# A change to a kernel

A Trainium2 kernel in raw Bass. Each change is traced through the code before it is run; then its result is given, and at the end why.

## The inputs

From the reference program:

~~~python
D_MODEL = 1024
BATCH = 1
SEQ = 1024
DEPTH = 2
GRID_W = 64
CTX_LEN = 256
HEAD_DIM = 64
GROUP_HEADS = 4
GROUP_WIDTH = GROUP_HEADS * HEAD_DIM
N_MIXERS = 4
MIX_WIDTH = N_MIXERS * GROUP_WIDTH
KV_HEADS = 2
KV_GROUPS = GROUP_HEADS // KV_HEADS
KV_WIDTH = KV_HEADS * HEAD_DIM
GDN_CONV = 3
GDN_CHUNK = 64
HGRN_CHUNK = 16
Q_BLOCK = 128
WINDOW = 128
ROPE_THETA = 10000.0
D_FF = 2816
FFN_CONV = 3
N_MOD = 6
EPS = 1e-6
NEG = -1e30
F32 = jnp.float32
IN_SIZES = (
    3 * GROUP_WIDTH,
    GROUP_WIDTH,
    2 * GROUP_HEADS,
    2 * GROUP_HEADS,
    GROUP_WIDTH,
    2 * KV_WIDTH,
    GROUP_WIDTH,
    2 * KV_WIDTH,
    GROUP_WIDTH,
    2 * GROUP_WIDTH,
    GROUP_WIDTH,
    GROUP_WIDTH,
)
IN_WIDTH = sum(IN_SIZES)
kernel_name = 'hybrid_parallel_heads_dit_block'
_drawn_inputs = setup_inputs
def setup_inputs(seed: int = 0) -> dict:
    key = jax.random.key(seed)
    ks = jax.random.split(key, 25)
    def normal(k, shape, scale):
        return jax.random.normal(k, shape, F32) * scale
    def gain(k, shape):
        return 1.0 + 0.05 * jax.random.normal(k, shape, F32)
    dt = jnp.exp(jax.random.uniform(ks[14], (DEPTH, 2, GROUP_HEADS), F32, math.log(1e-3), math.log(1e-1)))
    return {
        'x': normal(ks[0], (BATCH, SEQ, D_MODEL), 1.0),
        'c': normal(ks[1], (BATCH, D_MODEL), 1.0),
        'ctx': normal(ks[2], (BATCH, CTX_LEN, D_MODEL), 1.0),
        'c_ctx': normal(ks[3], (D_MODEL,), 1.0),
        'ada_w': normal(ks[4], (DEPTH, D_MODEL, N_MOD * D_MODEL), D_MODEL ** -0.5),
        'ada_b': normal(ks[5], (DEPTH, N_MOD * D_MODEL), 0.02),
        'norm_pre_mix': gain(ks[6], (DEPTH, D_MODEL)),
        'norm_post_mix': gain(ks[7], (DEPTH, D_MODEL)),
        'norm_pre_ffn': gain(ks[8], (DEPTH, D_MODEL)),
        'norm_post_ffn': gain(ks[9], (DEPTH, D_MODEL)),
        'w_in': normal(ks[10], (DEPTH, D_MODEL, IN_WIDTH), D_MODEL ** -0.5),
        'w_out': normal(ks[11], (DEPTH, MIX_WIDTH, D_MODEL), MIX_WIDTH ** -0.5),
        'gdn_conv_w': normal(ks[12], (DEPTH, GDN_CONV, 3 * GROUP_WIDTH), GDN_CONV ** -0.5),
        'gdn_a_log': jnp.log(jax.random.uniform(ks[13], (DEPTH, 2, GROUP_HEADS), F32, 1.0, 16.0)),
        'gdn_dt_bias': dt + jnp.log(-jnp.expm1(-dt)),
        'gdn_norm': gain(ks[15], (DEPTH, HEAD_DIM)),
        'attn_q_norm': gain(ks[16], (DEPTH, HEAD_DIM)),
        'attn_k_norm': gain(ks[17], (DEPTH, HEAD_DIM)),
        'swa_sink': normal(ks[18], (DEPTH, GROUP_HEADS), 0.5),
        'hgrn_lb_raw': normal(ks[19], (DEPTH, 2, GROUP_WIDTH), 0.5),
        'hgrn_norm': gain(ks[20], (DEPTH, HEAD_DIM)),
        'ffn_w_up': normal(ks[21], (DEPTH, D_MODEL, 2 * D_FF), D_MODEL ** -0.5),
        'ffn_conv_w': normal(ks[22], (DEPTH, FFN_CONV, 2 * D_FF), FFN_CONV ** -0.5),
        'ffn_conv_b': normal(ks[23], (DEPTH, 2 * D_FF), 0.02),
        'ffn_w_down': normal(ks[24], (DEPTH, D_FF, D_MODEL), D_FF ** -0.5),
    }
def setup_inputs(seed=0):
    import zlib
    import numpy as np
    out = dict(_drawn_inputs(seed))
    spreads = {}
    factors = {'gdn_norm': 2.953,
     'attn_q_norm': 8.0,
     'attn_k_norm': 8.0,
     'swa_sink': 59.076,
     'hgrn_lb_raw': 7.213,
     'hgrn_norm': 2.904,
     'ffn_conv_b': 4.096}
    for name, (base, spread) in spreads.items():
        noise = np.random.default_rng([zlib.crc32(name.encode()), seed]).standard_normal(out[name].shape)
        drawn = base * np.exp(spread * noise) if base else spread * noise
        out[name] = jnp.asarray(drawn.astype(out[name].dtype))
    for name, factor in factors.items():
        out[name] = (out[name] * factor).astype(out[name].dtype)
    return out
~~~

## The kernel

This version passes the check below. Parts that the changes do not touch are left out, as marked.

~~~python
from contextlib import ExitStack
import numpy as np
import concourse.bass as bass
from concourse import mybir
ALU = mybir.AluOpType
ACT = mybir.ActivationFunctionType
F32 = mybir.dt.float32
U32 = mybir.dt.uint32
AX_X = mybir.AxisListType.X
P = 128
D_MODEL = 1024
SEQ = 1024
CTX = 256
T = SEQ + CTX
DEPTH = 2
HD = 64
H = 4
KD = D_MODEL // P
NT = T // P
# ... lines 20 to 25 left out
LEVELS = 7
T_GDN, T_Z, T_BQ, T_BK, T_BV, T_CQ, T_CK, T_CV, T_HQ, T_HF, T_HI, T_HG, T_BETA = (
    0, 6, 8, 10, 11, 12, 14, 15, 16, 18, 22, 24, 26)
N_IN = 27
# ... lines 30 to 35 left out
V_GCONV = V_POST_FFN + KD
# ... lines 37 to 44 left out
V_LB = V_DTB + 1
V_SINK = V_LB + DEPTH * 4
NV = V_SINK + H
C_IDENT = 0
C_ONES = C_IDENT + P
# ... lines 50 to 59 left out
SEGS = ((0, 512), (512, 512), (1024, 256))
# ... lines 61 to 90 left out
def consume(eng, sem, n=1):
    eng.wait_ge(sem, n)
    eng.sem_inc(sem, -n)
def settle(eng, ins, own):
    ins.then_inc(own, 1)
    consume(eng, own)
def publish(eng, ins, own, *sems):
    settle(eng, ins, own)
    for s in sems:
        eng.sem_inc(s, 1)
class Chip:
# ... lines 102 to 107 left out
    def sb(self, stack, name, shape, dt=F32):
        return stack.enter_context(self.nc.sbuf_tensor(f"{name}_{self.count}", shape, dt))
    def banks(self, stack, name, n):
        return stack.enter_context(self.nc.psum_tensor(f"{name}_{self.count}", [P, n * 512], F32))
    def sem(self, stack, name):
        return stack.enter_context(self.nc.semaphore(f"{name}_{self.count}"))
    def sems(self, stack, name, n):
        return [self.sem(stack, f"{name}{i}") for i in range(n)]
    def const(self, col, n=P):
        return self.consts[:, col:col + n]
    def vec(self, col, n=1):
        return self.vecs[:, col:col + n]
# ... lines 120 to 123 left out
def load_phase(k, a):
    with k.phase() as st:
        loaded, own = k.sem(st, "loaded"), k.sem(st, "own")
        with k.nc.Block() as block:
            @block.sync
            def _(sp):
                sp.dma_start(k.consts[:, :], a["consts"][:, 0:N_MIX]).then_inc(loaded, 16)
# ... lines 131 to 136 left out
def modulation_phase(k, a, layer):
    n_it = N_MOD * D_MODEL // 512
    with k.phase() as st:
        w = k.sb(st, "ada_w", [P, 2, KD, 512])
        ps = [k.banks(st, f"mod_ps{s}", 1) for s in range(2)]
# ... lines 142 to 144 left out
        own = k.sem(st, "own")
        with k.nc.Block() as block:
# ... lines 147 to 165 left out
            def _(dve):
                for s in range(2):
                    dve.sem_inc(w_free[s], 1)
                    dve.sem_inc(ps_free[s], 1)
                consume(dve, vec_in, 16)
                with dve.Fori(0, n_it // 2) as i:
                    for s in range(2):
                        consume(dve, ps_full[s])
                        dve.sem_inc(w_free[s], 1)
                        cols = bass.ds((i * 2 + s) * 4, 4)
# ... lines 176 to 180 left out
                for m, col in ((1, V_PRE_MIX), (4, V_PRE_FFN)):
                    part = k.mods[:, m * KD:(m + 1) * KD, :]
                    settle(dve, dve.tensor_scalar(part, part, 1.0, None, ALU.add), own)
                    settle(dve, dve.tensor_tensor(part, part, widen(k.vec(col, KD), 2), ALU.mult), own)
                for m, col in ((2, V_POST_MIX), (5, V_POST_FFN)):
                    part = k.mods[:, m * KD:(m + 1) * KD, :]
                    settle(dve, dve.tensor_tensor(part, part, widen(k.vec(col, KD), 2), ALU.mult), own)
                lb0, lb1 = k.vec(V_LB, 4), k.vec(V_LB + 4, 4)
# ... lines 189 to 191 left out
                else:
                    settle(dve, dve.tensor_tensor(k.lb[:, 0:4], lb1, lb0, ALU.subtract), own)
                for s in range(2):
                    consume(dve, w_free[s])
        own_a, go, back = k.sem(st, "own_a"), k.sem(st, "go"), k.sem(st, "back")
        with k.nc.Block() as block:
            @block.scalar
            def _(act):
# ... lines 200 to 205 stand in the diff
    return [(0, SEQ, 0)] + ([(SEQ, n, 1)] if n > SEQ else [])
def row_factor(k, st, dve, act_sems, ps, r, n, own, width, eps=EPS):
    settle(dve, dve.tensor_scalar(r[:, 0:n], ps[:, 0:n], 1.0 / width, eps, ALU.mult, ALU.add), own)
    publish(dve, dve.reciprocal(r[:, 0:n], r[:, 0:n]), own, act_sems)
def norm_phase(k, n, m_shift, m_scale, spill=None):
    with k.phase() as st:
        sq = k.sb(st, "sq", [P, 2, T])
        acc = k.sb(st, "acc", [P, T])
        r = k.sb(st, "r", [P, T])
        ps = k.banks(st, "ps", 3)
        sq_full, sq_free = k.sems(st, "sq_full", 2), k.sems(st, "sq_free", 2)
        acc_pe, sum_dve, inv_act, root_dve = (k.sem(st, s) for s in ("acc_pe", "sum_dve", "inv_act", "root_dve"))
        scaled = k.sem(st, "scaled")
        own_a, own_v, spilled = k.sem(st, "own_a"), k.sem(st, "own_v"), k.sem(st, "spilled")
        with k.nc.Block() as block:
            @block.scalar
            def _(act):
# ... lines 223 to 228 left out
                for t in range(KD):
                    consume(act, scaled)
                    for lo, hi, s in token_parts(n):
                        last = act.activation(k.hT[:, t, lo:hi], k.hT[:, t, lo:hi], ACT.Identity,
                                              bias=k.mods[:, m_shift * KD + t, s:s + 1])
                settle(act, last, own_a)
            @block.vector
            def _(dve):
                for t in range(KD):
                    consume(dve, sq_full[t % 2])
                    if t == 0:
                        ins = dve.tensor_copy(acc[:, 0:n], sq[:, 0, 0:n])
                    else:
                        ins = dve.tensor_tensor(acc[:, 0:n], acc[:, 0:n], sq[:, t % 2, 0:n], ALU.add)
# ... lines 243 to 251 left out
                for t in range(KD):
                    for lo, hi, s in token_parts(n):
                        ins = dve.scalar_tensor_tensor(k.hT[:, t, lo:hi], k.xT[:, t, lo:hi],
                                                       k.mods[:, m_scale * KD + t, s:s + 1], r[:, lo:hi],
                                                       ALU.mult, ALU.mult)
                        if hi < n:
                            ins.then_inc(own_v, 1)
                            consume(dve, own_v)
                    ins.then_inc(scaled, 1)
            @block.tensor
            def _(pe):
# ... lines 263 to 266 left out
                mm.then_inc(sum_dve, 1)
# ... lines 268 to 274 left out
        for lo, width in SEGS:
# ... lines 276 to 279 left out
def input_projection_phase(k, a, layer):
    with k.phase() as st:
        w = k.sb(st, "w_in", [P, 2, KD, P])
        out = k.sb(st, "rows", [P, 2, T])
        ps = [k.banks(st, f"ps{s}", 3) for s in range(2)]
        w_full, w_free = k.sems(st, "w_full", 2), k.sems(st, "w_free", 2)
        ps_full, ps_free = k.sems(st, "ps_full", 2), k.sems(st, "ps_free", 2)
        out_free = k.sems(st, "out_free", 2)
        own = k.sem(st, "own")
# ... lines 289 to 292 left out
        def multiply(pe, s):
            consume(pe, w_full[s], 16)
            consume(pe, ps_free[s])
            products(pe, ps[s], w[:, s], k.hT, KD, T).then_inc(ps_full[s], 1)
        def collect(act, s, tile):
            consume(act, ps_full[s])
            act.sem_inc(w_free[s], 1)
            consume(act, out_free[s], 16)
            publish(act, act.activation(out[:, s, :], ps[s][:, 0:T], ACT.Copy), own, ps_free[s])
            act.dma_start(k.rows[tile], out[:, s, :]).then_inc(out_free[s], 16)
        with k.nc.Block() as block:
# ... lines 304 to 316 left out
            def _(act):
                for s in range(2):
                    act.sem_inc(w_free[s], 1)
                    act.sem_inc(ps_free[s], 1)
                    act.sem_inc(out_free[s], 16)
# ... lines 322 to 329 left out
def matmul_into_phase(k, w_dram, n_k, rhs, dest, n, add):
    with k.phase() as st:
        w = k.sb(st, "w", [P, 2, n_k, P])
        ps = [k.banks(st, f"ps{s}", 3) for s in range(2)]
        w_full, w_free = k.sems(st, "w_full", 2), k.sems(st, "w_free", 2)
        ps_full, ps_free = k.sems(st, "ps_full", 2), k.sems(st, "ps_free", 2)
        own = k.sem(st, "own")
        with k.nc.Block() as block:
# ... lines 338 to 344 left out
            def _(pe):
                with pe.Fori(0, KD // 2) as i:
                    for s in range(2):
                        consume(pe, w_full[s], 16)
                        consume(pe, ps_free[s])
                        products(pe, ps[s], w[:, s], rhs, n_k, n).then_inc(ps_full[s], 1)
            @block.vector
            def _(dve):
                for s in range(2):
                    dve.sem_inc(w_free[s], 1)
                    dve.sem_inc(ps_free[s], 1)
                with dve.Fori(0, KD // 2) as i:
                    for s in range(2):
                        consume(dve, ps_full[s])
                        dve.sem_inc(w_free[s], 1)
                        target = dest[:, i * 2 + s, 0:n]
                        if add:
                            ins = dve.tensor_tensor(target, ps[s][:, 0:n], target, ALU.add)
                        else:
                            ins = dve.tensor_copy(target, ps[s][:, 0:n])
# ... lines 365 to 368 left out
def residual_phase(k, y, n, m_gate, reload=None):
    with k.phase() as st:
# ... lines 371 to 373 left out
        ps = k.banks(st, "ps", 3)
        sq_full, sq_free = k.sems(st, "sq_full", 2), k.sems(st, "sq_free", 2)
        acc_pe, sum_dve, inv_act, root_dve = (k.sem(st, s) for s in ("acc_pe", "sum_dve", "inv_act", "root_dve"))
        own_a, own_v, x_in, scaled = (k.sem(st, s) for s in ("own_a", "own_v", "x_in", "scaled"))
        own_p = k.sem(st, "own_p")
        with k.nc.Block() as block:
# ... lines 380 to 388 left out
            def _(dve):
# ... lines 390 to 404 left out
                for t in range(KD):
# ... lines 406 to 411 left out
                    ins.then_inc(scaled, 1)
# ... lines 413 to 421 left out
            def _(pe):
# ... lines 423 to 426 left out
                mm.then_inc(sum_dve, 1)
# ... lines 428 to 436 left out
        self.width, self.factor, self.rope, self.to_tokens = width, factor, rope, to_tokens
def rows_phase(k, jobs, trig=None):
    with k.phase() as st:
# ... lines 440 to 443 left out
        ps = [k.banks(st, f"ps{s}", 3) for s in range(2)]
        ps_rot = k.banks(st, "ps_rot", 2)
        raw_in, raw_free = k.sems(st, "raw_in", 2), k.sems(st, "raw_free", 2)
        centre_dve, taps_act, y_dve, sq_pe, sum_dve, inv_act, root_dve = (
            k.sem(st, s) for s in ("centre_dve", "taps_act", "y_dve", "sq_pe", "sum_dve", "inv_act", "root_dve"))
# ... lines 449 to 451 left out
        with k.nc.Block() as block:
            @block.sync
            def _(sp):
                for j, job in enumerate(jobs):
                    if j >= 2:
                        consume(sp, raw_free[j % 2])
                    sp.dma_start(raw[:, j % 2, :], k.rows[job.tile]).then_inc(raw_in[j % 2], 16)
            @block.scalar
            def _(act):
                for j, job in enumerate(jobs):
# ... lines 462 to 470 left out
                    act.sem_inc(raw_free[s], 1)
# ... lines 472 to 475 left out
                    elif job.rope or job.to_tokens is not None:
                        act.sem_inc(y_dve, 1)
# ... lines 478 to 480 left out
            def _(dve):
                for j, job in enumerate(jobs):
                    s = j % 2
                    if job.taps is not None:
# ... lines 485 to 492 left out
                        dve.sem_inc(taps_act, 1)
# ... lines 494 to 547 left out
        ps = [k.banks(st, f"ps{s}", 3) for s in range(2)]
        z_in = k.sems(st, "z_in", 2)
        o_act, sq_pe, sum_dve, inv_act, root_dve = (
            k.sem(st, s) for s in ("o_act", "sq_pe", "sum_dve", "inv_act", "root_dve"))
# ... lines 552 to 620 left out
def gdn_phase(k, qkv, bg, both):
    with k.phase() as st:
# ... lines 623 to 634 left out
        S = k.sb(st, "S", [P, 2, H, P])
# ... lines 636 to 647 left out
        sem = {n: k.sems(st, n, 2) for n in names}
        own = {e: k.sem(st, f"own_{e}") for e in ("act", "dve", "pool")}
# ... lines 650 to 654 left out
        after = [k.const(C_STR + (1 - d) * P) for d in range(2)]
# ... lines 656 to 661 left out
        with k.nc.Block() as block:
# ... lines 663 to 692 left out
            def _(dve):
# ... lines 694 to 696 left out
                with dve.Fori(0, NT):
# ... lines 698 to 731 left out
                    for d in range(2):
# ... lines 733 to 740 left out
                        dve.sem_inc(sem["state_pe"][d], 1)
# ... lines 742 to 860 left out
def hgrn_rows_phase(k, q, f, kk, v):
    with k.phase() as st:
# ... lines 863 to 867 left out
        with k.nc.Block() as block:
            @block.sync
            def _(sp):
                for j, t in enumerate(tiles):
                    if j >= 2:
                        consume(sp, raw_free[j % 2])
                    sp.dma_start(raw[:, j % 2, :], k.rows[t]).then_inc(raw_in[j % 2], 16)
                for a in range(2):
                    sp.dma_start(v[:, a, :], k.rows[T_HI + a]).then_inc(direct, 16)
# ... lines 877 to 890 left out
            def _(dve):
                for j in range(4):
# ... lines 893 to 895 left out
                    last = dve.tensor_scalar(f[:, j, :], f[:, j, :], one_less, k.lb[:, j:j + 1], ALU.mult, ALU.add)
                settle(dve, last, own_v)
def hgrn_phase(k, q, f, kk, v, both):
    with k.phase() as st:
# ... lines 900 to 902 left out
        tot = [k.sb(st, f"tot{l}", [P, 2, 2 * (P >> l)]) for l in range(LEVELS + 1)]
        attn = k.sb(st, "attn", [P, 2, H, P])
        krt = k.sb(st, "krt", [P, 2, 2, P])
        vt = k.sb(st, "vt", [P, 2, 2, P])
# ... lines 907 to 910 left out
        sem = {n: k.sems(st, n, 2) for n in names}
        own = {e: k.sem(st, f"own_{e}") for e in ("act", "dve", "pool")}
# ... lines 913 to 915 left out
        with k.nc.Block() as block:
            @block.scalar
            def _(act):
                with act.Fori(0, NT) as i:
                    for d in range(2):
                        col = bass.ds(chunk_of(d, i) * P, P)
# ... lines 922 to 927 left out
                    for d in range(2):
                        consume(act, sem["tr_act"][d])
                        act.activation(krt[:, d], two(B[d][0]), ACT.Copy)
                        publish(act, act.activation(vt[:, d], two(B[d][1]), ACT.Copy), own["act"], sem["tok_pe"][d])
# ... lines 932 to 936 left out
            def _(dve):
                dve.memset(attn[:, :, :, :], 0.0)
                settle(dve, dve.memset(state[:, :, :, :], 0.0), own["dve"])
                for d in range(2):
                    dve.sem_inc(sem["state_pe"][d], 1)
                with dve.Fori(0, NT):
                    for l in range(-1, LEVELS):
                        for d in range(2):
                            mask = ident if l < 0 else k.const(C_LVL + (d * LEVELS + l) * P)
                            consume(dve, sem["lv_dve"][d])
                            dve.sem_inc(sem["read_pool"][d], 1)
                            for p in range(2):
                                ins = dve.copy_predicated(attn[:, d, p::2, :], spread(mask, 2).bitcast(U32),
                                                          two(B[d][2 * ((l + 1) % 2) + p]))
                                settle(dve, ins, own["dve"])
                            dve.sem_inc(sem["free1_pe" if l % 2 == 0 else "free0_pe"][d], 1)
                    for d in range(2):
                        dve.sem_inc(sem["attn_pe"][d], 1)
                    for d in range(2):
# ... lines 956 to 962 left out
                        dve.sem_inc(sem["state_pe"][d], 1)
# ... lines 964 to 966 left out
            def _(pool):
                with pool.Fori(0, NT):
# ... lines 969 to 973 left out
                    for l in range(LEVELS):
                        w = 1 << l
                        for d in range(2):
                            late, early = (1, 0) if d == 0 else (0, 1)
                            blocks = tot[l][:, d, :].rearrange("p (n x) -> p n x", x=2)
# ... lines 979 to 988 left out
            def _(pe):
                with pe.Fori(0, NT):
                    for l in range(-1, LEVELS):
                        for d in range(2):
# ... lines 993 to 998 left out
                            for h in range(H):
                                rows, a = slice(HD * (h % 2), HD * (h % 2 + 1)), h // 2
# ... lines 1001 to 1012 left out
                    for d in range(2):
# ... lines 1014 to 1019 left out
                        for h in range(H):
                            a, p = h // 2, h % 2
                            mm = pe.matmul(B[d][2][HD * p:HD * (p + 1), a * P:(a + 1) * P],
                                           vt[:, d, a, HD * p:HD * (p + 1)], attn[:, d, h, :],
                                           start=False, stop=True, skip_group_check=True)
                        mm.then_inc(sem["o_act"][d], 1)
                        for a in range(2):
                            mm = pe.matmul(B[d][3][:, a * P:(a + 1) * P], krt[:, d, a, :], vt[:, d, a, :],
                                           start=True, stop=True)
                        mm.then_inc(sem["su_dve"][d], 1)
def hgrn_group(k):
    with k.phase() as st:
        both = k.sb(st, "both", [P, 2, 2, T])
        with ExitStack() as inner:
            q, v = k.sb(inner, "q", [P, 2, T]), k.sb(inner, "v", [P, 2, T])
            f, kk = k.sb(inner, "f", [P, 4, T]), k.sb(inner, "kk", [P, 4, T])
# ... lines 1036 to 1208 stand in the diff
        with k.nc.Block() as block:
            @block.sync
            def _(sp):
                sp.dma_start(trig[:, :], a["consts"][:, N_MIX:NC]).then_inc(came, 16)
                consume(sp, came, 16)
def attention_groups(k, a, with_ctx):
    with k.phase() as st:
        table = k.sb(st, "trig", [P, NC - N_MIX])
        band, trig = table[:, 0:3 * P], table[:, 3 * P:]
        trig_phase(k, a, table)
        for window, tq, tk, tv, out in ((False, T_BQ, T_BK, T_BV, 2), (True, T_CQ, T_CK, T_CV, 4)):
            with ExitStack() as inner:
                k.count += 1
                q = k.sb(inner, "q", [P, 2, T])
                kT = k.sb(inner, "kT", [P, T])
                vT = k.sb(inner, "vT", [P, T])
                vt = k.sb(inner, "vt", [P, NT, P])
                jobs = [Job(tq, q[:, 0, :], rope=True), Job(tq + 1, q[:, 1, :], rope=True), Job(tk, kT[:, :], rope=True)]
                if not window:
                    for job, col in zip(jobs, (V_QNORM, V_QNORM, V_KNORM)):
# ... lines 1229 to 1235 stand in the diff
        y = k.sb(st, "y", [P, 2, T])
        ps = [k.banks(st, f"ps{s}", 3) for s in range(2)]
        w_full, w_free = k.sems(st, "w_full", 2), k.sems(st, "w_free", 2)
        ps_act, ps_free = k.sems(st, "ps_act", 2), k.sems(st, "ps_free", 2)
        centre_dve, taps_act, gate_pool, y_free = (k.sems(st, s, 2) for s in ("centre_dve", "taps_act", "gate_pool", "y_free"))
        own = {e: k.sem(st, f"own_{e}") for e in ("act", "dve", "pool")}
        parts = conv_parts(n)
        with k.nc.Block() as block:
            @block.sync
            def _(sp):
                with sp.Fori(0, KH) as i:
# ... lines 1247 to 1250 left out
            def _(pe):
                with pe.Fori(0, KH) as i:
                    for s in range(2):
                        consume(pe, w_full[s], 16)
                        consume(pe, ps_free[s])
                        products(pe, ps[s], w[:, s], k.hT, KD, n).then_inc(ps_act[s], 1)
            @block.scalar
            def _(act):
                for s in range(2):
                    act.sem_inc(w_free[s], 1)
                with act.Fori(0, KH) as i:
                    for s in range(2):
                        tile = s * KF + half * KH + i
                        consume(act, ps_act[s])
                        act.sem_inc(w_free[s], 1)
# ... lines 1266 to 1268 left out
                        publish(act, act.activation(y[:, s, 0:n], ps[s][:, 0:n], ACT.Identity,
                                                    scale=k.taps[:, s, 1:2], bias=k.taps[:, s, 3:4]),
# ... lines 1271 to 1276 left out
            def _(dve):
                for s in range(2):
                    dve.sem_inc(ps_free[s], 1)
                with dve.Fori(0, KH) as i:
                    for s in range(2):
# ... lines 1282 to 1289 left out
                        dve.sem_inc(ps_free[s], 1)
                        dve.sem_inc(taps_act[0] if s == 0 else gate_pool[1], 1)
# ... lines 1292 to 1294 left out
            def _(pool):
                for s in range(2):
                    pool.sem_inc(y_free[s], 1)
# ... lines 1298 to 1304 left out
def ffn(k, a, layer, n):
    with k.phase() as st:
        f = k.sb(st, "f", [P, KD, T])
        with ExitStack() as inner:
            g = k.sb(inner, "g", [P, KH, T])
            for half in range(2):
                ffn_up_phase(k, a, layer, half, g, n)
                matmul_into_phase(k, a["w_down"][layer, half], KH, g, f, n, add=half == 1)
        residual_phase(k, f, n, 5)
def store_phase(k, a):
    with k.phase() as st:
        done = k.sem(st, "done")
        with k.nc.Block() as block:
            @block.sync
            def _(sp):
                sp.dma_start(a["out"], k.xT[:, :, 0:SEQ]).then_inc(done, 16)
                consume(sp, done, 16)
def build(nc, a):
    k = Chip(nc)
    with ExitStack() as st:
        k.rows = nc.dram_tensor("rows", (N_IN, P, T), F32).ap()
        k.consts = k.sb(st, "consts", [P, N_MIX])
        k.vecs = k.sb(st, "vecs", [P, NV])
        k.mods = k.sb(st, "mods", [P, N_MOD * KD, 2])
# ... lines 1329 to 1334 stand in the diff
        load_phase(k, a)
        for layer in range(DEPTH):
            with_ctx = layer < DEPTH - 1
            n = T if with_ctx else SEQ
            modulation_phase(k, a, layer)
            norm_phase(k, T, 0, 1)
            input_projection_phase(k, a, layer)
            gdn_group(k)
            attention_groups(k, a, with_ctx)
            hgrn_group(k)
            with ExitStack() as inner:
                k.count += 1
                y = k.sb(inner, "mixed", [P, KD, T])
                matmul_into_phase(k, a["w_out"][layer], KD, k.hT, y, n, add=False)
# ... lines 1349 to 1352 left out
def layouts(x, c, ctx, c_ctx, ada_w, ada_b, norm_pre_mix, norm_post_mix, norm_pre_ffn, norm_post_ffn,
            w_in, w_out, gdn_conv_w, gdn_a_log, gdn_dt_bias, gdn_norm, attn_q_norm, attn_k_norm,
            swa_sink, hgrn_lb_raw, hgrn_norm, ffn_w_up, ffn_conv_w, ffn_conv_b, ffn_w_down):
    def cols(v):
# ... lines 1357 to 1363 left out
    w_in, vecs, ins = np.asarray(w_in), [], []
    for l in range(DEPTH):
# ... lines 1366 to 1370 left out
        last = np.zeros((D_MODEL, P), w.dtype)
        last[:, BETA_ROW:BETA_ROW + 8] = beta
        last[:, G_ROW:G_ROW + 8] = a
        ins.append(tiles(np.concatenate([qkv_z, rest, last], 1), KD))
        v = np.zeros((P, NV), np.float32)
        v[:, V_ADAB:V_ADAB + 48] = cols(ada_b[l])
        for col, vec in ((V_PRE_MIX, norm_pre_mix), (V_POST_MIX, norm_post_mix), (V_PRE_FFN, norm_pre_ffn),
                         (V_POST_FFN, norm_post_ffn)):
            v[:, col:col + KD] = cols(vec[l])
        v[:, V_GCONV:V_GCONV + 18] = cols(gdn_conv_w[l])
        v[:, V_FCONV:V_FCONV + 6 * KF] = cols(ffn_conv_w[l])
        v[:, V_FBIAS:V_FBIAS + 2 * KF] = cols(ffn_conv_b[l])
        for col, vec in ((V_GNORM, gdn_norm), (V_QNORM, attn_q_norm), (V_KNORM, attn_k_norm), (V_HNORM, hgrn_norm)):
            v[:HD, col] = vec[l]
            v[HD:, col] = vec[l]
# ... lines 1386 to 1392 stand in the diff
    out["w_up"] = np.stack([tiles(w, KD) for w in np.asarray(ffn_w_up)])
    out["w_down"] = np.stack([np.stack([tiles(w[h * KH * P:(h + 1) * KH * P], KH) for h in range(2)])
                              for w in np.asarray(ffn_w_down)])
    out["consts"] = constants()
    return {n: np.ascontiguousarray(v) for n, v in out.items()}
def kernel(**inputs):
    import concourse.bacc as bacc
    from concourse.bass_utils import run_bass_kernel_spmd
    nc = bacc.Bacc("TRN2", target_bir_lowering=False, num_devices=1)
    arrays = {f"in_{n}_dram": v for n, v in layouts(**inputs).items()}
    aps = {n[3:-5]: nc.dram_tensor(n, v.shape, mybir.dt.from_np(v.dtype), kind="ExternalInput").ap()
           for n, v in arrays.items()}
    aps["out"] = nc.dram_tensor("out_0_dram", (P, KD, SEQ), F32, kind="ExternalOutput").ap()
# ... lines 1406 to 1409 left out
~~~

## The check

Each version is built for the chip and then run in the instruction-level simulator with its race detector on. The run must end, and the outputs must be finite and agree with the reference within bounds. A version can fail by a data race, a semaphore race, a deadlock, NaN or inf, wrong values, a read of memory that it has not written, or a refusal by the build. The simulator fills memory that was never written with NaN and refuses most reads of bytes that still belong to an earlier tile. The race detector takes semaphore waits and drains, with what follows from them, as order. Queue order serves between TensorE's matmuls and transposes, except in the row-tile case below; on another engine it does not order a compute instruction's write after an earlier compute instruction's read, whatever the distance. It also counts as data races, when nothing orders them, two engines on one PSUM bank and 32-partition quadrant, reads included; two matmuls from different row tiles of one tiling mode into one bank and quadrant; and two Pool instructions in which different Q7 cores both read or both write the same 16 partitions, the cores being counted from each operand's start partition. A wait on an engine's compute instruction covers its earlier compute instructions. Most reads of SBUF or PSUM bytes last written under another tensor's name are refused, padding included.

## Change 1, to the kernel above

~~~diff
--- before.py
+++ after.py
@@ -200,6 +200,7 @@
                 if layer:
                     act.activation(k.lb[:, 4:8], k.lb[:, 0:4], ACT.Sigmoid, scale=-1.0)
                     settle(act, act.activation(k.lb[:, 0:4], k.lb[:, 0:4], ACT.Sigmoid), own_a)
+                act.activation(k.sink[:, :], k.vec(V_SINK, H), ACT.Copy, scale=float(HD ** 0.5))
                 settle(act, act.activation(k.expa[:, :], k.vec(V_ALOG), ACT.Exp), own_a)
                 settle(act, act.activation(k.expa[:, :], k.expa[:, :], ACT.Copy, scale=-1.0), own_a)
 def token_parts(n):
@@ -1036,173 +1037,213 @@
             hgrn_rows_phase(k, q, f, kk, v)
             hgrn_phase(k, q, f, kk, v, both)
         gate_phase(k, both, 6, T_HG, V_HNORM)
-def attention_phase(k, q, kT, vt, oT_tile, window, band, with_ctx):
+def attention_phase(k, q, kT, vt, oT_tile, window, band, sink, with_ctx):
     with k.phase() as st:
         qs = k.sb(st, "qs", [P, 2, P])
-        near = k.sb(st, "near", [P, 3 * P])
+        near = k.sb(st, "near", [P, 2, 3 * P])
         prob = k.sb(st, "prob", [P, 2, T])
         probT = k.sb(st, "probT", [P, 2, NT, P])
         otok = k.sb(st, "otok", [P, 2 * P])
         mx = k.sb(st, "mx", [P, 2, 2])
         tot = k.sb(st, "tot", [P, 2, 2])
         ps = [k.banks(st, f"score{s}", 3) for s in range(2)]
-        pt = [k.banks(st, f"turn{s}", 1) for s in range(2)]
-        q_pe, q_act = k.sem(st, "q_pe"), k.sem(st, "q_act")
-        names = "score_dve mx_act prob_pe sum_dve turn_full turn_free turned_pe out_dve score_free".split()
+        turned_ps = k.banks(st, "turned", 1)
+        out_ps = k.banks(st, "out", 1)
+        q_pe = k.sem(st, "q_pe")
+        names = "score_dve mx_act prob_pe sum_dve turn_full turn_free".split()
         sem = {n: k.sems(st, n, 2) for n in names}
-        otok_pe = k.sem(st, "otok_pe")
+        out_dve, out_free, otok_pe, turn_out, out_taken = (
+            k.sem(st, n) for n in ("out_dve", "out_free", "otok_pe", "turn_out", "out_taken"))
         own = {e: k.sem(st, f"own_{e}") for e in ("act", "dve")}
         scale = HD ** -0.5
-        order = ((0, 0), (0, 1), (1, 0), (1, 1))
-        def keys_of(chunk, kind):
-            if kind == "ctx":
-                return [(0, kT[:, SEQ:T])]
-            if not window:
-                return [(lo, kT[:, lo:lo + w]) for lo, w in SEGS]
-            return [(256, kT[:, SEQ:T]), (512, near[:, 0:(3 if kind == "middle" else 2) * P])]
+        def width(kind):
+            return {"ctx": CTX, "all": T, "first": CTX + 2 * P, "last": CTX + 2 * P, "middle": CTX + 3 * P}[kind]
+        def score_parts(x, g, parity, kind):
+            rows = slice(HD * g, HD * (g + 1))
+            query = qs[rows, x, :]
+            if kind == "all":
+                return [(lo, query, kT[rows, lo:lo + w]) for lo, w in SEGS]
+            parts = [(256, query, kT[rows, SEQ:T])]
+            if kind != "ctx":
+                parts.append((512, query, near[rows, parity, 0:width(kind) - CTX]))
+            if window:
+                parts.append((256 + width(kind), k.consts[rows, C_ONES:C_ONES + P], sink[rows, 2 * g + x:2 * g + x + 1]))
+            return parts
         def span(kind):
-            lo = 256 if window and kind != "ctx" else 0
-            n = {"ctx": CTX, "all": T, "first": CTX + 2 * P, "last": CTX + 2 * P, "middle": CTX + 3 * P}[kind]
-            return lo, n
+            lo = 0 if kind == "all" else 256
+            return lo, lo + width(kind) + (1 if window else 0)
         def key_chunk(chunk, kind, j):
-            if kind == "ctx":
-                return SEQ // P + j
-            if not window:
+            if kind == "all":
                 return j
             if j < CTX // P:
                 return SEQ // P + j
             return chunk + j - CTX // P - (0 if kind == "first" else 1)
         def batches(kind):
-            n = span(kind)[1] // P
-            return [(c, min(4, n - c), (c // 4) % 2) for c in range(0, n, 4)]
-        def tensor_step(pe, chunk, kind):
+            n = width(kind) // P
+            size = 4 if n > 5 else (n + 1) // 2 if n > 2 else n
+            return [(c, min(size, n - c), i % 2) for i, c in enumerate(range(0, n, size))]
+        def columns(chunk):
+            return bass.ds(chunk * P, P)
+        def score_product(pe, part, g, last):
+            col, stationary, moving = part
+            mm = pe.matmul(ps[g][:, col:col + moving.shape[1]], stationary, moving, start=True, stop=True)
+            if last:
+                mm.then_inc(sem["score_dve"][g], 1)
+        def tensor_first(pe, chunk, parity, kind):
             consume(pe, q_pe)
-            def scores(x, g):
-                consume(pe, sem["score_free"][g])
-                rows = slice(HD * g, HD * (g + 1))
-                for col, keys in keys_of(chunk, kind):
-                    mm = pe.matmul(ps[g][:, col:col + keys.shape[1]], qs[rows, x, :], keys[rows, :],
-                                   start=True, stop=True)
-                mm.then_inc(sem["score_dve"][g], 1)
-            def values(x, g):
+            for g in range(2):
+                parts = score_parts(0, g, parity, kind)
+                for i, part in enumerate(parts):
+                    score_product(pe, part, g, i == len(parts) - 1)
+        def tensor_out(pe):
+            consume(pe, otok_pe)
+            for a in range(2):
+                mm = pe.transpose(turned_ps[:, a * P:(a + 1) * P], otok[:, a * P:(a + 1) * P], k.const(C_IDENT))
+            mm.then_inc(turn_out, 1)
+            consume(pe, out_taken)
+        def tensor_step(pe, prev, cur, nxt):
+            chunk, parity, kind = cur
+            for h in range(4):
+                x, g = h // 2, h % 2
+                if h < 2:
+                    parts = score_parts(1, g, parity, kind)
+                else:
+                    parts = score_parts(0, g, nxt[1], nxt[2]) if nxt else []
+                if h % 2 == 0 and parts:
+                    consume(pe, q_pe)
                 consume(pe, sem["prob_pe"][g])
-                for c, n, b in batches(kind):
-                    consume(pe, sem["turn_free"][b])
+                turns = batches(kind)
+                done = 0
+                for i, (c, n, b) in enumerate(turns):
                     for j in range(c, c + n):
-                        mm = pe.transpose(pt[b][:, (j - c) * P:(j - c + 1) * P], prob[:, g, j * P:(j + 1) * P],
+                        mm = pe.transpose(turned_ps[:, (j - c) * P:(j - c + 1) * P], prob[:, g, j * P:(j + 1) * P],
                                           k.const(C_IDENT))
                     mm.then_inc(sem["turn_full"][b], 1)
-                for c, n, b in batches(kind):
-                    consume(pe, sem["turned_pe"][b])
-                    for j in range(c, c + n):
-                        mm = pe.matmul(ps[g][:, 0:HD], probT[:, g, j, :],
-                                       vt[:, key_chunk(chunk, kind, j), HD * g:HD * (g + 1)],
-                                       start=(j == 0), stop=(c + n == span(kind)[1] // P and j == c + n - 1))
-                mm.then_inc(sem["out_dve"][g], 1)
-            for x in range(2):
-                scores(x, 0)
-                scores(x, 1)
-                values(x, 0)
-                values(x, 1)
-            consume(pe, otok_pe)
-            consume(pe, sem["turn_free"][0])
-            for a in range(2):
-                mm = pe.transpose(pt[0][:, a * P:(a + 1) * P], otok[:, a * P:(a + 1) * P], k.const(C_IDENT))
-            mm.then_inc(sem["turn_full"][0], 1)
+                    if done < len(parts):
+                        score_product(pe, parts[done], g, done == len(parts) - 1)
+                        done += 1
+                    consume(pe, sem["turn_free"][b])
+                if h == 0 and prev is not None:
+                    tensor_out(pe)
+                while done < len(parts):
+                    score_product(pe, parts[done], g, done == len(parts) - 1)
+                    done += 1
+                consume(pe, out_free)
+                for j in range(width(kind) // P):
+                    mm = pe.matmul(out_ps[:, 0:HD], probT[:, g, j, :],
+                                   vt[:, key_chunk(chunk, kind, j), HD * g:HD * (g + 1)],
+                                   start=(j == 0), stop=(j == width(kind) // P - 1))
+                mm.then_inc(out_dve, 1)
+        def exponentials(act, g, kind):
+            lo, hi = span(kind)
+            consume(act, sem["mx_act"][g])
+            publish(act, act.activation(prob[:, g, 0:hi - lo], ps[g][:, lo:hi], ACT.Exp, bias=mx[:, g, 1:2],
+                                        scale=scale, accum_out=tot[:, g, 0:1]), own["act"],
+                    sem["prob_pe"][g], sem["sum_dve"][g])
+        def copy_near(act, cur):
+            chunk, parity, kind = cur
+            if window and kind != "ctx":
+                start = (chunk if kind == "first" else chunk - 1) * P
+                w = width(kind) - CTX
+                act.activation(near[:, parity, 0:w], kT[:, bass.ds(start, w)], ACT.Copy)
+        def scalar_first(act, cur):
+            copy_near(act, cur)
+            act.activation(qs[:, 1, :], q[:, 1, columns(cur[0])], ACT.Copy)
+            publish(act, act.activation(qs[:, 0, :], q[:, 0, columns(cur[0])], ACT.Copy), own["act"], q_pe, q_pe)
+            for g in range(2):
+                exponentials(act, g, cur[2])
+        def scalar_out(act, prev):
+            consume(act, turn_out)
+            publish(act, act.activation(k.hT[:, oT_tile:oT_tile + 2, columns(prev[0])],
+                                        turned_ps[:, 0:2 * P].rearrange("p (a f) -> p a f", f=P), ACT.Copy),
+                    own["act"], out_taken)
         def turn(eng, g, b, kind, copy, name):
             for c, n, bb in batches(kind):
                 if bb == b:
                     consume(eng, sem["turn_full"][b])
-                    publish(eng, copy(probT[:, g, c:c + n, :], pt[b][:, 0:n * P].rearrange("p (c f) -> p c f", f=P)),
-                            own[name], sem["turn_free"][b], sem["turned_pe"][b])
-        def scalar_step(act, chunk, kind):
-            consume(act, q_act)
-            if window and kind != "ctx":
-                n_near = (3 if kind == "middle" else 2) * P
-                start = (chunk if kind == "first" else chunk - 1) * P
-                act.activation(near[:, 0:n_near], kT[:, bass.ds(start, n_near)], ACT.Copy)
-            publish(act, act.activation(qs[:, :, :], q[:, :, bass.ds(chunk * P, P)] if not isinstance(chunk, int)
-                                        else q[:, :, chunk * P:(chunk + 1) * P], ACT.Copy), own["act"], q_pe)
-            lo, n = span(kind)
-            for x in range(2):
-                for g in range(2):
-                    consume(act, sem["mx_act"][g])
-                    if window:
-                        settle(act, act.activation(tot[:, g, 1:2], k.vec(V_SINK + 2 * g + x), ACT.Exp,
-                                                   bias=mx[:, g, 1:2]), own["act"])
-                    publish(act, act.activation(prob[:, g, 0:n], ps[g][:, lo:lo + n], ACT.Exp, bias=mx[:, g, 1:2],
-                                                scale=scale, accum_out=tot[:, g, 0:1]), own["act"],
-                            sem["prob_pe"][g], sem["sum_dve"][g])
-                for g in range(2):
-                    turn(act, g, 0, kind, lambda o, s: act.activation(o, s, ACT.Copy), "act")
-            consume(act, sem["turn_full"][0])
-            cols = bass.ds(chunk * P, P) if not isinstance(chunk, int) else slice(chunk * P, (chunk + 1) * P)
-            publish(act, act.activation(k.hT[:, oT_tile:oT_tile + 2, cols],
-                                        pt[0][:, 0:2 * P].rearrange("p (a f) -> p a f", f=P), ACT.Copy), own["act"],
-                    sem["turn_free"][0])
-        def vector_step(dve, chunk, kind):
-            lo, n = span(kind)
-            for x in range(2):
-                for g in range(2):
-                    consume(dve, sem["score_dve"][g])
-                    if window and kind != "ctx":
-                        blocks = {"first": [(512 + P, 2)], "last": [(512, 0)], "middle": [(512, 0), (512 + 2 * P, 2)]}
-                        for col, m in blocks[kind]:
-                            part = ps[g][:, col:col + P]
-                            settle(dve, dve.tensor_tensor(part, part, band[:, m * P:(m + 1) * P], ALU.add), own["dve"])
-                    settle(dve, dve.reduce_max(mx[:, g, 0:1], ps[g][:, lo:lo + n], AX_X), own["dve"])
-                    if window:
-                        settle(dve, dve.tensor_scalar(mx[:, g, 0:1], mx[:, g, 0:1], scale, k.vec(V_SINK + 2 * g + x),
-                                                      ALU.mult, ALU.max), own["dve"])
-                        ins = dve.tensor_scalar(mx[:, g, 1:2], mx[:, g, 0:1], -1.0, None, ALU.mult)
-                    else:
-                        ins = dve.tensor_scalar(mx[:, g, 1:2], mx[:, g, 0:1], -scale, None, ALU.mult)
-                    publish(dve, ins, own["dve"], sem["mx_act"][g])
-                for g in range(2):
-                    turn(dve, g, 1, kind, dve.tensor_copy, "dve")
-                    h = 2 * g + x
-                    consume(dve, sem["sum_dve"][g])
-                    if window:
-                        settle(dve, dve.tensor_tensor(tot[:, g, 0:1], tot[:, g, 0:1], tot[:, g, 1:2], ALU.add),
-                               own["dve"])
-                    settle(dve, dve.reciprocal(tot[:, g, 0:1], tot[:, g, 0:1]), own["dve"])
-                    consume(dve, sem["out_dve"][g])
-                    publish(dve, dve.tensor_scalar(otok[:, h * HD:(h + 1) * HD], ps[g][:, 0:HD], tot[:, g, 0:1], None,
-                                                   ALU.mult), own["dve"], sem["score_free"][g])
+                    publish(eng, copy(probT[:, g, c:c + n, :],
+                                      turned_ps[:, 0:n * P].rearrange("p (c f) -> p c f", f=P)),
+                            own[name], sem["turn_free"][b])
+        def scalar_step(act, prev, cur, nxt):
+            for h in range(4):
+                g = h % 2
+                turn(act, g, 0, cur[2], lambda o, s: act.activation(o, s, ACT.Copy), "act")
+                if h == 0 and prev is not None:
+                    scalar_out(act, prev)
+                if h == 0 and nxt:
+                    copy_near(act, nxt)
+                if h < 2:
+                    exponentials(act, g, cur[2])
+                elif nxt:
+                    exponentials(act, g, nxt[2])
+                if h % 2 and nxt:
+                    publish(act, act.activation(qs[:, h // 2, :], q[:, h // 2, columns(nxt[0])], ACT.Copy),
+                            own["act"], q_pe)
+        def maximum(dve, g, kind):
+            lo, hi = span(kind)
+            consume(dve, sem["score_dve"][g])
+            for col, m in {"first": [(512 + P, 2)], "last": [(512, 0)],
+                           "middle": [(512, 0), (512 + 2 * P, 2)]}.get(kind, []):
+                part = ps[g][:, col:col + P]
+                settle(dve, dve.tensor_tensor(part, part, band[:, m * P:(m + 1) * P], ALU.add), own["dve"])
+            settle(dve, dve.reduce_max(mx[:, g, 0:1], ps[g][:, lo:hi], AX_X), own["dve"])
+            publish(dve, dve.tensor_scalar(mx[:, g, 1:2], mx[:, g, 0:1], -scale, None, ALU.mult), own["dve"],
+                    sem["mx_act"][g])
+        def vector_first(dve, cur):
+            for g in range(2):
+                maximum(dve, g, cur[2])
+        def vector_step(dve, prev, cur, nxt):
+            for h in range(4):
+                x, g = h // 2, h % 2
+                head = 2 * g + x
+                consume(dve, sem["sum_dve"][g])
+                settle(dve, dve.reciprocal(tot[:, g, 1:2], tot[:, g, 0:1]), own["dve"])
+                turn(dve, g, 1, cur[2], dve.tensor_copy, "dve")
+                if h < 2:
+                    maximum(dve, g, cur[2])
+                elif nxt:
+                    maximum(dve, g, nxt[2])
+                consume(dve, out_dve)
+                publish(dve, dve.tensor_scalar(otok[:, head * HD:(head + 1) * HD], out_ps[:, 0:HD], tot[:, g, 1:2],
+                                               None, ALU.mult), own["dve"], out_free)
             dve.sem_inc(otok_pe, 1)
-            dve.sem_inc(q_act, 1)
-        def schedule(eng, step):
+        last_latent = SEQ // P - 1
+        tail = [(c, 0, "ctx") for c in range(SEQ // P, NT)] if with_ctx else []
+        def chunks(eng, step):
             if window:
-                step(eng, 0, "first")
-                with eng.Fori(1, SEQ // P - 1) as i:
-                    step(eng, i, "middle")
-                step(eng, SEQ // P - 1, "last")
+                step(eng, None, (0, 0, "first"), (1, 1, "middle"))
+                with eng.Fori(0, 2) as i:
+                    for u in range(2):
+                        step(eng, (2 * i + u, u, ""), (2 * i + u + 1, 1 - u, "middle"), (2 * i + u + 2, u, "middle"))
+                step(eng, (4, 0, ""), (5, 1, "middle"), (6, 0, "middle"))
+                step(eng, (5, 1, ""), (6, 0, "middle"), (7, 1, "last"))
+                step(eng, (6, 0, ""), (7, 1, "last"), tail[0] if tail else None)
             else:
-                with eng.Fori(0, SEQ // P) as i:
-                    step(eng, i, "all")
-            if with_ctx:
-                for c in range(SEQ // P, NT):
-                    step(eng, c, "ctx")
+                step(eng, None, (0, 0, "all"), (1, 0, "all"))
+                with eng.Fori(1, last_latent) as i:
+                    step(eng, (i - 1, 0, ""), (i, 0, "all"), (i + 1, 0, "all"))
+                step(eng, (last_latent - 1, 0, ""), (last_latent, 0, "all"), tail[0] if tail else None)
+            for n, cur in enumerate(tail):
+                step(eng, (cur[0] - 1, 0, ""), cur, tail[n + 1] if n + 1 < len(tail) else None)
+        first = (0, 0, "first" if window else "all")
+        final = (tail[-1] if tail else (last_latent, 0, ""))
         with k.nc.Block() as block:
             @block.tensor
             def _(pe):
-                schedule(pe, tensor_step)
+                tensor_first(pe, *first)
+                chunks(pe, tensor_step)
+                tensor_out(pe)
             @block.scalar
             def _(act):
-                act.sem_inc(sem["turn_free"][0], 1)
-                schedule(act, scalar_step)
-                consume(act, q_act)
-                consume(act, sem["turn_free"][0])
+                scalar_first(act, first)
+                chunks(act, scalar_step)
+                scalar_out(act, final)
             @block.vector
             def _(dve):
-                dve.sem_inc(q_act, 1)
-                dve.sem_inc(sem["turn_free"][1], 1)
-                for g in range(2):
-                    dve.sem_inc(sem["score_free"][g], 1)
-                schedule(dve, vector_step)
-                for g in range(2):
-                    consume(dve, sem["score_free"][g])
-                consume(dve, sem["turn_free"][1])
+                dve.sem_inc(out_free, 1)
+                vector_first(dve, first)
+                chunks(dve, vector_step)
+                consume(dve, out_free)
 def trig_phase(k, a, trig):
     with k.phase() as st:
         came = k.sem(st, "came")
@@ -1229,7 +1270,7 @@
                         job.width, job.factor = HD, k.vec(col)
                 jobs.append(Job(tv, vT[:, :], to_tokens=vt))
                 rows_phase(k, jobs, trig)
-                attention_phase(k, q, kT, vt, out, window, band, with_ctx)
+                attention_phase(k, q, kT, vt, out, window, band, k.sink, with_ctx)
 def ffn_up_phase(k, a, layer, half, g, n):
     with k.phase() as st:
         w = k.sb(st, "w_up", [P, 2, KD, P])
@@ -1329,6 +1370,7 @@
         k.cact = k.sb(st, "cact", [P, KD, 2])
         k.lb = k.sb(st, "lb", [P, 8])
         k.expa = k.sb(st, "expa", [P, 1])
+        k.sink = k.sb(st, "sink", [P, H])
         k.taps = k.sb(st, "taps", [P, 2, 4])
         k.xT = k.sb(st, "xT", [P, KD, T])
         k.hT = k.sb(st, "hT", [P, KD, T])
@@ -1386,7 +1428,7 @@
         v[G_ROW:G_ROW + 8, V_ALOG] = np.asarray(gdn_a_log[l]).reshape(-1)
         v[G_ROW:G_ROW + 8, V_DTB] = np.asarray(gdn_dt_bias[l]).reshape(-1)
         v[:, V_LB:V_LB + 8] = cols(hgrn_lb_raw)
-        v[:, V_SINK:V_SINK + H] = np.asarray(swa_sink[l])[None, :]
+        v[::HD, V_SINK:V_SINK + H] = np.asarray(swa_sink[l])[None, :]
         vecs.append(v)
     out["w_in"], out["vecs"] = np.stack(ins), np.stack(vecs)
     out["w_out"] = np.stack([tiles(w, KD) for w in np.asarray(w_out)])
~~~

### Trace

1. Hunks in order.
- Modulation: an ACT Copy writes `k.sink` [128,4] from `V_SINK`, scaled by 8.
- `attention_phase`: `near` gains two parities. The PSUM banks become `score0` 3, `score1` 3, `turned` 1, `out` 1. The semaphores become q_pe, six pairs, out_dve, out_free, otok_pe, turn_out and out_taken. Scores of the next head are interleaved with the transposes of the present one.
- The sink becomes an extra score column, made by a matmul of ones by `sink`.
- `schedule` becomes `chunks`, with first steps and a trailing `tensor_out`/`scalar_out`.
- The caller passes `k.sink`; `build` allocates it; `layouts` fills `V_SINK` only at partitions 0 and 64.

2. Sink bytes. Does PE read `k.sink` only after it is written? The Copy is followed by `settle(act, ... k.expa ...)` on the same engine, and a wait on a later instruction covers it. That block ends long before attention. All 128 rows and 4 columns are written. `k.vecs` was awaited by `consume(dve, vec_in, 16)` in the preceding block. The source is 0 off partitions 0 and 64, because `v = np.zeros(...)`. Closed.

3. Sink value. The stationary operand is `k.consts[rows, C_ONES:C_ONES + P]` (K=64, M=128) and the moving one is [64,1], both starting at partition 0 or 64. Each half holds one nonzero row, so every output row is 8·sink. Exp uses `scale` = 1/8 and bias −max/8, giving exp(sink − m). `accum_out` sums `prob` over width+1 columns, so the old separate addition is replaced. The filling lines of C_ONES are left out; its name and a width of at least P support ones.

4. Columns. Middle: context 256..511, near 512..895, sink at 256+640=896, span (256, 897). First and last: near 512..767, sink 768, span end 769. Window ctx: sink 512, end 513. Full ctx: 256..511. All: 0..1279. Every column read by `reduce_max` is written. No product crosses a bank: 256..511 lies in bank 0 and 512..896 in bank 1. Near and sink both use `start=True` in one bank; by the Trainium skill's PSUM page this clears bits, not data, and neither accumulates afterwards.

5. Row tiles. Could two row tiles write one bank? `ps[g]` is written only from rows 64g..64g+63; the value products went to `out_ps`. `turned_ps` and `out_ps` receive full K=128 work only. Each bank thus has one row tile. PSUM totals 3+3+1+1 = 8 banks.

6. PE writing `ps[g]`. At h=0 (g=0) PE does `consume(pe, sem["prob_pe"][g])`, which ACT publishes after Exp has finished reading `ps[0]`. DVE's maximum precedes Exp through `mx_act`. The other score buffer may be in Exp meanwhile, but in other banks. Closed.

7. `turned_ps`. Middle has 5 key blocks, size 3: batches (0,3,0), (3,2,1). All has 10: (0,4,0), (4,4,1), (8,2,0). First and last: (0,2,0), (2,2,1). Ctx: (0,2,0). After each batch PE executes `consume(pe, sem["turn_free"][b])`, so the single bank has one user at a time. `tensor_out` comes after the turns and waits `out_taken` before returning.

8. `prob` rewritten by the next Exp while PE still transposes it? The dangerous case is full attention into ctx: one score part, so `score_dve` fires after batch 0, before batches 1 and 2. ACT's `turn` waits `turn_full[0]` twice, the second time for batch 2, and only then runs `exponentials`. With two batches the last has b=1; DVE's `turn` awaits it before `maximum`, and `mx_act` carries that to ACT. With one batch ACT itself waits. Closed in each shape.

9. `probT` and `out_ps`. `probT[:, g]` is rewritten after a `turn_full` that follows the older value products in PE order. Value products come after all `turn_free` waits. `out_free` starts at 1, PE consumes one per head, DVE returns one after its scaling; the last is consumed at the end.

10. `qs` and q_pe. `scalar_first` increments q_pe twice; `tensor_first` takes one and h=0 takes one. ACT at h=1 rewrites `qs[:, 0]` after Exp of head 1's successor, whose score came after all x=0 scores. At h=3 it rewrites `qs[:, 1]` after Exp of the next chunk's g=1 score, later than all x=1 scores. Over N steps 2+2(N−1)=2N increments meet 1+N+(N−1)=2N consumes. Can a wait be met by the wrong increment? All increments come from ACT in order, each after a settle, so each value means what PE supposes.

11. `near`. Chunk 0 uses parity 0, and chunk 1 parity 1 is copied at h=0 of step 0. In the Fori, i=0,u=0: cur chunk 1 parity 1, nxt 2 parity 0. i=1,u=1: cur 4 parity 0, nxt 5 parity 1. Then 5, 6 and 7 continue. The parity overwritten belonged to the previous chunk, whose x=1 scores ACT's earlier Exp already follows. The copy is not settled itself, but the h=1 `publish(..., q_pe)` waits on a later ACT instruction before PE reads at h=2. Last: start 768, width 256, inside kT.

12. `tot` and `mx`. DVE consumes `sum_dve[g]` and settles the reciprocal into `tot[:, g, 1:2]` before `maximum` permits the next Exp to overwrite `tot[:, g, 0:1]`. `mx[:, g, 1:2]` is rewritten after that same `sum_dve`, hence after Exp's read. The old scaling has settled before the next reciprocal of that g.

13. Output lag. DVE increments `otok_pe` after four settled writes. PE transposes them in the next step at h=0, before that step's value products; DVE's next `otok` write waits `out_dve` behind those. N increments meet N−1 in-step uses plus the final one.

14. Deadlock walk, step 1 h=0. PE has q_pe from ACT's h=3 and `prob_pe[0]` from ACT's h=2. Batch 0 is taken by ACT, batch 1 by DVE after `sum_dve`. PE then needs `otok_pe`, given by DVE after the previous out product, already issued. ACT goes from its turns to `scalar_out`, PE gets `out_taken`, issues part 2, and DVE computes the maximum. At h=1 `prob_pe[1]` is already up. No cycle. With `nxt` None, parts are empty and ACT and DVE skip alike.

15. Schedule. Window covers 0, 1–4, 5, 6, 7, then 8 and 9 if ctx. Full covers 0, 1–6, 7, then the tail. `final` is 9 or 7, matching the last cur. Without ctx the last step has no next and stays balanced. `bass.ds` with an integer start already occurs in the old first step.

16. Space: `near` adds 1536 bytes in a phase far smaller than the FFN one, and `k.sink` 16 bytes globally. The global total cannot be formed, as N_MIX is left out.

17. Weighing. No fault was met. The riskiest new access is the early score product that lets the next Exp overwrite `prob` during transposes; it closes by `consume(eng, sem["turn_full"][b])` in `turn` ahead of `exponentials` or `maximum`. Residual doubt lies in unseen constants and the global space total. The forecast is a pass.

Verdict before the run: it passes the check (chance of passing: 85 in 100).

### Result

The version passed the check.

## Why change 1 passed

A near version failed with a data race:

~~~text
RaceCondition: Single-core race (core 0)
READ(tot_14) without proper synchronization with prior op WRITE(tot_14) which is Activation instruction #310, but this READ is only synchronized with Activation instructions through #308.
Prior Instruction I-2813 : ACT Activation out=[dt.float32@prob_14_set:[[2560, 128], [1, 1280]], dt.float32@tot_14_set:[[4, 128], [1, 1]]] in=[dt.float32@score0_14_set:[[1536, 128], [1, 1280]], dt.float32@mx_14_set+1:[[4, 128], [1, 1]], 0.125, 0] func=ActivationFunctionType.Exp  update:S[own_act_14]++1
Current Instruction I-3248 : DVE Reciprocal out=[dt.float32@tot_14_set+1:[[4, 128], [1, 1]]] in=[dt.float32@tot_14_set:[[4, 128], [1, 1]]]  update:S[own_dve_14]++1
~~~

From that version to this one:

~~~diff
--- before.py
+++ after.py
@@ -1197,4 +1197,6 @@
                 x, g = h // 2, h % 2
                 head = 2 * g + x
+                consume(dve, sem["sum_dve"][g])
+                settle(dve, dve.reciprocal(tot[:, g, 1:2], tot[:, g, 0:1]), own["dve"])
                 turn(dve, g, 1, cur[2], dve.tensor_copy, "dve")
                 if h < 2:
@@ -1202,6 +1204,4 @@
                 elif nxt:
                     maximum(dve, g, nxt[2])
-                consume(dve, sem["sum_dve"][g])
-                settle(dve, dve.reciprocal(tot[:, g, 1:2], tot[:, g, 0:1]), own["dve"])
                 consume(dve, out_dve)
                 publish(dve, dve.tensor_scalar(otok[:, head * HD:(head + 1) * HD], out_ps[:, 0:HD], tot[:, g, 1:2],
~~~

The weakest place is `tot[:, g, 0:1]`, a single column per group with no second buffer. Each Exp writes it through `accum_out=tot[:, g, 0:1]`, and DVE's `maximum` is what releases the next Exp of that g, by publishing `sem["mx_act"][g]`.

The version holds because DVE first runs `consume(dve, sem["sum_dve"][g])` and settles `dve.reciprocal(tot[:, g, 1:2], tot[:, g, 0:1])`. The reciprocal of the sum is then already in column 1 when `maximum` lets ACT overwrite column 0. The later scaling reads only column 1.

The near version had those two lines after `maximum`. Its next Exp was already free to write `tot` while the reciprocal of the former head was still to read it. The message names that pair: Exp I-2813 (Activation #310) writes `tot_14`, and Reciprocal I-3248 reads it, synchronized only through #308. The Exp is 1280 wide and reads `score0_14`, so it is g=0 of an "all" chunk. The message gives no head, but the Exp that the reciprocal follows is covered by its `sum_dve[g]` wait, so the uncovered one is the next Exp of that g, which `maximum` had released.

The rule comes from the check and the message: a wait on an engine's compute instruction covers it and the engine's earlier compute instructions, not a later one. The Trainium skill's architecture page likewise has engines ordered only by semaphores.

On a chip. No chip run of this version is shown, and a pass in the simulator leaves that open.

The trace in hindsight. The forecast was right. Step 12 decided it: the reciprocal is settled "before `maximum` permits the next Exp to overwrite", which is exactly the order the near version lacked. Step 17 ranked the overwrite of `prob` as riskiest; the near run shows that `tot` also depends on the order of these lines. Step 3 rested on the left-out filling of C_ONES, and step 16 could not form the space total without N_MIX; the pass settles both doubts for the build and the simulator.

To carry over. When the next head's work is moved ahead of the present head's finish, check each single-buffered statistic: its last read must be settled before, or covered by, the signal that lets the other engine write it again.
